# A change to a kernel

A Trainium2 kernel in Tile. Each change is traced through the code before it is run; then its result is given, and at the end why.

## The inputs

From the reference program:

~~~python
D_MODEL = 1024
BATCH = 1
SEQ = 256
DEPTH = 2
GRID_W = 64
CTX_LEN = 256
HEAD_DIM = 128
FNET_GROUPS = 4
FNET_GROUP_DIM = 64
FNET_WIDTH = FNET_GROUPS * FNET_GROUP_DIM
GQA_Q_HEADS = 6
GQA_KV_HEADS = 2
GQA_GROUP = GQA_Q_HEADS // GQA_KV_HEADS
AB_IN_WIDTH = FNET_WIDTH + (GQA_Q_HEADS + 2 * GQA_KV_HEADS) * HEAD_DIM
AB_OUT_WIDTH = FNET_WIDTH + GQA_Q_HEADS * HEAD_DIM
ROPE_THETA = 10000.0
Q_BLOCK = 128
NA_HEADS = 8
NA_WIDTH = NA_HEADS * HEAD_DIM
NA_KH = 8
NA_KW = 16
NA_ROWS_PER_BLOCK = Q_BLOCK // GRID_W
NEG_INF = -1e30
N_EXPERTS = 64
TOP_K = 8
EXPERT_DIM = 256
SHARED_DIM = 256
ROUTE_SCALE = 2.5
MOE_BLOCK = 128
DN_ALPHA = (2 * DEPTH) ** 0.25
DN_BETA = (8 * DEPTH) ** -0.25
N_EVEN = (DEPTH + 1) // 2
N_ODD = DEPTH // 2
LN_EPS = 1e-6
RMS_EPS = 1e-6
kernel_name = "hybrid_fourier_gqa_natten_moe_deepnorm"
_drawn_inputs = setup_inputs
def setup_inputs(seed: int = 0) -> dict:
    key = jax.random.key(seed)
    ks = iter(jax.random.split(key, 32))
    D = D_MODEL
    def nrm(shape, scale):
        return jax.random.normal(next(ks), shape, jnp.float32) * scale
    return {
        "x": nrm((BATCH, SEQ, D), 1.0),
        "c": nrm((BATCH, D), 1.0),
        "ctx": nrm((BATCH, CTX_LEN, D), 1.0),
        "c_ctx": nrm((D,), 1.0),
        "w_mod": nrm((DEPTH, D, 6 * D), 0.5 * D ** -0.5),
        "b_mod": nrm((DEPTH, 6 * D), 0.02),
        "ln1_g": 1.0 + nrm((DEPTH, D), 0.05),
        "ln1_b": nrm((DEPTH, D), 0.02),
        "ln2_g": 1.0 + nrm((DEPTH, D), 0.05),
        "ln2_b": nrm((DEPTH, D), 0.02),
        "ab_w_in": nrm((N_EVEN, D, AB_IN_WIDTH), D ** -0.5),
        "ab_w_fnet": nrm((N_EVEN, FNET_GROUPS, FNET_GROUP_DIM, FNET_GROUP_DIM), FNET_GROUP_DIM ** -0.5),
        "ab_q_norm": 1.0 + nrm((N_EVEN, HEAD_DIM), 0.05),
        "ab_k_norm": 1.0 + nrm((N_EVEN, HEAD_DIM), 0.05),
        "ab_w_out": nrm((N_EVEN, AB_OUT_WIDTH, D), AB_OUT_WIDTH ** -0.5 * DN_BETA),
        "na_w_in": nrm((N_ODD, D, 3 * NA_WIDTH), D ** -0.5),
        "na_rpb": nrm((N_ODD, NA_HEADS, 2 * NA_KH - 1, 2 * NA_KW - 1), 0.5),
        "na_w_out": nrm((N_ODD, NA_WIDTH, D), NA_WIDTH ** -0.5 * DN_BETA),
        "moe_w_router": nrm((DEPTH, D, N_EXPERTS), D ** -0.5),
        "moe_bias": nrm((DEPTH, N_EXPERTS), 0.01),
        "moe_w_gate": nrm((DEPTH, N_EXPERTS, D, EXPERT_DIM), D ** -0.5),
        "moe_w_up": nrm((DEPTH, N_EXPERTS, D, EXPERT_DIM), D ** -0.5),
        "moe_w_down": nrm((DEPTH, N_EXPERTS, EXPERT_DIM, D), EXPERT_DIM ** -0.5 * DN_BETA),
        "sh_w_gate": nrm((DEPTH, D, SHARED_DIM), D ** -0.5),
        "sh_w_up": nrm((DEPTH, D, SHARED_DIM), D ** -0.5),
        "sh_w_down": nrm((DEPTH, SHARED_DIM, D), SHARED_DIM ** -0.5 * DN_BETA),
    }
def setup_inputs(seed=0):
    import zlib
    import numpy as np
    out = dict(_drawn_inputs(seed))
    spreads = {}
    factors = {'ctx': 3.64, 'ab_q_norm': 8.0, 'ab_k_norm': 8.0, 'na_rpb': 8.0}
    for name, (base, spread) in spreads.items():
        noise = np.random.default_rng([zlib.crc32(name.encode()), seed]).standard_normal(out[name].shape)
        drawn = base * np.exp(spread * noise) if base else spread * noise
        out[name] = __import__('jax').numpy.asarray(drawn.astype(out[name].dtype))
    for name, factor in factors.items():
        out[name] = (out[name] * factor).astype(out[name].dtype)
    return out
~~~

## The kernel

This version passes the check below. Parts that the changes do not touch are left out, as marked.

~~~python
# ... lines 1 to 5 stand in the diff
from concourse import mybir
from concourse.bass import ds
from concourse._compat import with_exitstack
F32 = mybir.dt.float32
F32R = mybir.dt.float32r
BF = mybir.dt.bfloat16
I32 = mybir.dt.int32
AF = mybir.ActivationFunctionType
OP = mybir.AluOpType
AX = mybir.AxisListType
PSUM = bass.MemoryType.PSUM
DRAM = bass.MemoryType.DRAM
D = 1024
NTOK = 256
HD = 128
NE = 64
NJ = 8
FF = 256
ALPHA = 4.0 ** 0.25
EPS = 1e-6
SCALE = HD ** -0.5
RSCALE = 2.5
FAR = 4096.0
MAXB = 96
NK4 = 13
GRP = 2
SG = 8
class Plan:
    def __init__(self, layer):
        self.rank, self.cap, self.jobs = [], [], []
        if layer == 0:
            self.ahead = 3
            self.tail = 0
            by = {}
            d = self.ahead
            for lanes, n in ((5, 2), (4, 6), (3, 25), (2, 27), (1, 1)):
                by[lanes] = list(range(d, d + n))
# ... lines 43 to 54 stand in the diff
                k = min(range(3), key=lambda i: (done[i] + 0.5) / n[i])
                done[k] += 1
                if k == 0:
                    self.single(self.col(by[4].pop(0), 4))
                elif k == 1:
                    a, b, c = self.col(by[3].pop(0), 3), self.col(by[3].pop(0), 3), self.col(by[2].pop(0), 2)
                    self.jobs.append([(a, 0, 3, 0), (b, 3, 1, 0)])
                    self.jobs.append([(b, 0, 2, 32), (c, 2, 2, 0)])
                else:
                    self.pair(by[2].pop(0), by[2].pop(0))
            a, b = self.col(by[3].pop(0), 3), self.col(by[1].pop(0), 1)
            self.jobs.append([(a, 0, 3, 0), (b, 3, 1, 0)])
        else:
            self.ahead = 4
            self.pair(0, 1)
            self.pair(2, 3)
            big, rest = list(range(4, 9)), list(range(9, 63))
            for k in range(32):
                if k % 6 == 2:
                    self.single(self.col(big.pop(0), 4))
                elif rest:
                    self.pair(rest.pop(0), rest.pop(0))
            while rest:
                self.pair(rest.pop(0), rest.pop(0))
            self.single(self.col(63, 4))
        assert sorted(self.rank) == list(range(NE))
    def col(self, rank, lanes):
        self.rank.append(rank)
        self.cap.append(32 * lanes)
        return len(self.rank) - 1
    def single(self, c):
        self.jobs.append([(c, 0, 4, 0)])
    def pair(self, r0, r1):
        self.jobs.append([(self.col(r0, 2), 0, 2, 0), (self.col(r1, 2), 2, 2, 0)])
PLANS = [Plan(0), Plan(1)]
NJOB = [len(p.jobs) for p in PLANS]
@with_exitstack
def tile_block(ctx: ExitStack, tc: tile.TileContext, I, out):
    nc = tc.nc
    V, A, G, T, S = nc.vector, nc.scalar, nc.gpsimd, nc.tensor, nc.sync
    const = ctx.enter_context(tc.tile_pool(name="const", bufs=1))
    wp = ctx.enter_context(tc.tile_pool(name="wp", bufs=1))
    keep = ctx.enter_context(tc.tile_pool(name="keep", bufs=1))
    pp = ctx.enter_context(tc.tile_pool(name="pp", bufs=8, space=PSUM))
    dp = ctx.enter_context(tc.tile_pool(name="dp", bufs=1, space=DRAM))
    def bank(dt=F32):
        return pp.tile([128, 512], dt, name="bank", tag="bank")
    def w16(shape, name="w16", dt=F32):
        return wp.tile(shape, dt, name=name, tag="w16", bufs=4)
    def w8(shape, name="w8"):
        return wp.tile(shape, F32, name=name, tag="w8", bufs=3)
    def k4(shape, name="k4", dt=F32):
        return keep.tile(shape, dt, name=name, tag="k4", bufs=NK4)
    def k2(shape, name="k2", dt=F32):
        return keep.tile(shape, dt, name=name, tag="k2", bufs=5)
    def t8(shape, name="t8", dt=F32R):
        return keep.tile(shape, dt, name=name, tag="t8", bufs=4)
# ... lines 112 to 119 left out
        T.matmul(p, xh, wh, start=first, stop=False)
        T.matmul(p, xl, wh, start=False, stop=False)
        T.matmul(p, xh, wl, start=False, stop=last)
    class Stream:
        def __init__(self, ahead):
            self.items, self.n_load, self.n_work, self.ahead = [], 0, 0, ahead
        def add(self, load, work):
            self.items.append([load, work, None])
        def tick(self, n=1):
            for _ in range(n):
                if self.n_work == len(self.items):
                    return
                while self.n_load < min(self.n_work + self.ahead, len(self.items)):
                    it_ = self.items[self.n_load]
                    it_[2] = it_[0]()
                    self.n_load += 1
                it_ = self.items[self.n_work]
# ... lines 137 to 139 left out
        def drain(self):
            self.tick(len(self.items))
    ident = const.tile([128, 128], F32, name="ident")
    S.dma_start(ident, I["ident"])
    xt = []
    for t in range(4):
        x = k4([128, D], f"x{t}")
        src = I["x"] if t < 2 else I["ctx"]
        S.dma_start(x, src[0, (t % 2) * 128:(t % 2) * 128 + 128, :])
        xt.append(x)
    acc = {}
    cc = const.tile([16, 128], F32, name="cc")
    S.dma_start(cc[0:8], I["c"].rearrange("o (j p) -> (o j) p", p=128))
    S.dma_start(cc[8:16], I["c_ctx"].rearrange("(j p) -> j p", p=128))
    it = const.tile([128, 512], F32, name="it")
    G.iota(it, pattern=[[1, 512]], base=-int(FAR), channel_multiplier=0, allow_small_or_imprecise_dtypes=True)
    ib = const.tile([128, 160], BF, name="ib")
# ... lines 157 to 159 left out
    pid = const.tile([128, 1], F32, name="pid")
    G.iota(pid, pattern=[[1, 1]], base=0, channel_multiplier=1, allow_small_or_imprecise_dtypes=True)
    dif = k2([128, 128], "dif")
    G.iota(dif, pattern=[[1, 128]], base=0, channel_multiplier=-1, allow_small_or_imprecise_dtypes=True)
    ub = const.tile([128, 128], BF, name="ub")
    V.tensor_scalar(ub, dif, 0.0, None, op0=OP.is_gt)
    uinc = const.tile([64, 64], F32, name="uinc")
    V.tensor_scalar(uinc, dif[:64, :64], 0.0, None, op0=OP.is_ge)
    onesb = const.tile([128, 128], BF, name="onesb")
    V.memset(onesb, 1.0)
# ... lines 170 to 173 left out
    rkc, rko, capr, jmask = [], [], [], []
    for l, pl in enumerate(PLANS):
        r = const.tile([64, 2], F32, name=f"rkc{l}")
        V.tensor_scalar(r[:, 0:1], pid[:64], pl.ahead - 0.5, float(NE), op0=OP.is_gt, op1=OP.mult)
        V.tensor_scalar(r[:, 1:2], pid[:64], pl.ahead - 0.5, 1e6, op0=OP.is_lt, op1=OP.mult)
        V.tensor_sub(r[:, 1:2], r[:, 1:2], pid[:64])
        rkc.append(r)
    sel = const.tile([128, 2], F32, name="sel")
    S.dma_start(sel, I["sel"])
# ... lines 183 to 185 left out
    T.transpose(b0[:, :16], cc, ident[:16, :16])
# ... lines 187 to 190 left out
    def columns(src, name):
        t = const.tile([8, 128], F32, name=name + "r")
        S.dma_start(t, src.rearrange("(j p) -> j p", p=128))
        p = bank()
        T.transpose(p[:, :8], t, ident[:8, :8])
# ... lines 196 to 203 left out
    def mod_columns(l, raw, s, p):
        m = k2([128, 512], "mods")
# ... lines 206 to 210 left out
    def mod_bias(l):
        return columns(I["b_mod"][l, 0:D], f"bsh{l}"), columns(I["b_mod"][l, D:2 * D], f"bsc{l}")
    def mod_affine(l, raw, bsh, bsc):
        a = const.tile([128, NJ, 2], F32, name=f"acol{l}")
        b = const.tile([128, NJ, 2], F32, name=f"bcol{l}")
        V.tensor_add(b, raw[:, 0], bsh[:, :, None].to_broadcast([128, NJ, 2]))
        V.tensor_scalar(bsc, bsc, 1.0, None, op0=OP.add)
        V.tensor_add(a, raw[:, 1], bsc[:, :, None].to_broadcast([128, NJ, 2]))
        if l:
            g = columns(I["ln2_g"][l - 1], f"lg{l}")
            be = columns(I["ln2_b"][l - 1], f"lb{l}")
            tb = const.tile([128, NJ, 2], F32, name=f"tb{l}")
            V.tensor_mul(tb, a, be[:, :, None].to_broadcast([128, NJ, 2]))
            V.tensor_add(b, b, tb)
            V.tensor_mul(a, a, g[:, :, None].to_broadcast([128, NJ, 2]))
        acol[l], bcol[l] = a, b
    MODROW = {"g1": 0, "B2": 1, "A2": 2, "g2": 3, "lg": 4, "lb": 5}
    mwt = I["w_mod"].rearrange("l (j p) n -> l p j n", p=128)
    def mod_stream(st, l, slices, mp, raw=None):
        stt = {}
        def finish():
# ... lines 232 to 235 left out
            for sx in range(2):
                r = slice(8 * sx, 8 * sx + 8)
                G.dma_start(bm[r], I["b_mod"][l, 2 * D:].rearrange("(q j p) -> j q p", q=4, p=128))
                for q, nm in enumerate(("ln1_g", "ln1_b")):
                    G.dma_start(ln[r, q], I[nm][l].rearrange("(j p) -> j p", p=128))
            V.tensor_add(m, m, bm)
            V.tensor_scalar(m[:, 2], m[:, 2], 1.0, None, op0=OP.add)
# ... lines 243 to 245 left out
            V.tensor_scalar(ln, ln, ALPHA, None, op0=OP.mult)
# ... lines 247 to 277 left out
    def modrow(l, nm, s):
        return rows(rowsd[l, MODROW[nm], s], 128)
# ... lines 280 to 300 left out
    def softmax(p, nk, mixp, scale, bias=None):
        ps = k2([128, 512], "ps")
# ... lines 303 to 321 left out
    def project(w, out_mm, tick, n=4):
        ps = [bank() for _ in range(n)]
        for jj in range(0, NJ, 2):
# ... lines 325 to 358 left out
    def mixer_ab(mp, st, raw1):
# ... lines 360 to 378 left out
        for q, nm in enumerate(("ab_q_norm", "ab_k_norm")):
# ... lines 380 to 422 left out
        for n in (2, 1, 0):
            ps = project(ws[n], token_major(h), lambda: (st.tick(2), pend.pop(0)() if pend else None))
            for t in range(4):
# ... lines 426 to 429 left out
                elif n == 2:
                    A.copy(vf[1][:, t], ps[t][:, 256:])
                A.copy(pj[:, :nh * 128], ps[t][:, c0:c0 + nh * 128])
                pend.append(lambda pj=pj, t=t, n=n, nh=nh: heads(pj[:, :nh * 128], t, int(n == 2), (0, 2, 6)[n], nh))
        for f in pend:
            f()
        yh, yl = [[t8([128, 4, 512], "yT") for _ in range(2)] for _ in range(2)]
        dft = k4([128, 2, 512], "dft")
        S.dma_start(dft, I["dft"].rearrange("(t p) n -> p t n", p=128))
        cd = mp.tile([64, 2, 64], F32, name="cd")
        G.dma_start(cd, I["dftc"].rearrange("k a b -> a k b"))
        wf = mp.tile([64, 4, 64], F32, name="wf")
        G.dma_start(wf, I["ab_w_fnet"][0].rearrange("g a b -> a g b"))
# ... lines 443 to 474 left out
        def attend(h, s, t, ps):
# ... lines 476 to 479 left out
            transpose_P(ps, n * 128, PT, t * 128)
# ... lines 481 to 486 left out
            j, sl = 2 + h, slice(s * 256, s * 256 + 256)
            split(yh[j // 4][:, j % 4, sl], yl[j // 4][:, j % 4, sl], p[:, :256])
        units = [(h, s, t) for h in (2, 3, 4, 5, 0, 1) for s in range(2) for t in range(2)]
        extra = {2: lambda: fourier_a(0), 5: lambda: fourier_b(0), 8: lambda: fourier_a(1), 11: lambda: fourier_b(1)}
        sms = {}
        for i in range(len(units) + 2):
            if i < len(units):
                sms[i] = score(*units[i])
# ... lines 495 to 497 left out
            if i >= 2:
                attend(*units[i - 2], sms.pop(i - 2))
        return (lambda q, j, sl: (yh, yl)[q][j // 4][:, j % 4, sl]), wo
    def mixer_na(mp):
        W = I["na_w_in"][0].rearrange("(j p) n -> p j n", p=128)
        def load(c):
            w = w16([128, NJ, 512])
            S.dma_start(w, W[:, :, c * 512:c * 512 + 512])
# ... lines 506 to 508 left out
        for t in range(2):
            b = w8([128, 8, 256], name="bias")
            S.dma_start(b, I["na_bias"][t])
            bt.append(b)
        h = make_hT(1)
        yT = [k4([128, 4, 256], "yT") for _ in range(2)]
        kv, qT = {}, {}
        def fill(n, tick):
            kv[n] = w16([128, 8, 512], "kv")
            qT[n] = k4([128, 4, 256], "qT")
            wk, wq, wv = ws.pop(n)
            ps = project(wk, channel_major(h, 512), tick)
            for i in range(4):
                A.copy(kv[n][:, i], ps[i])
            if n == 0:
                ws[1] = [load(3)]
            ps = project(wq, channel_major(h, 256), tick)
            for i in range(4):
                A.activation(qT[n][:, i], ps[i][:, :256], AF.Copy, scale=SCALE)
            if n == 0:
                ws[1].append(load(1))
            ps = project(wv, token_major(h), tick)
            for i in range(4):
                A.copy(kv[n][:, 4 + i], ps[i])
            if n == 0:
                ws[1].append(load(5))
# ... lines 535 to 539 left out
        def attend(n, hh, t, ps):
# ... lines 541 to 543 left out
            transpose_P(ps, 512, PT, t * 128)
# ... lines 545 to 550 left out
        def attention(n):
            units = [(n, hh, t) for hh in range(4) for t in range(2)]
            sms = {}
            for i in range(len(units) + 2):
                if i < len(units):
                    sms[i] = score(*units[i])
                if i >= 2:
                    attend(*units[i - 2], sms.pop(i - 2))
                yield
        fill(0, lambda: None)
        g = attention(0)
        fill(1, lambda: next(g, None))
        for _ in g:
            pass
        wo = []
        for n in range(2):
            w = w16([128, NJ, 512])
            S.dma_start(w, I["na_w_out"][0].rearrange("(j p) n -> p j n", p=128)[:, :, n * 512:n * 512 + 512])
            wo.append(w)
# ... lines 570 to 573 left out
        pos_ = [[bank(), bank()] for _ in range(2)]
        todo = [(t, n, j) for t in range(2) for n in range(2) for j in range(4)]
        for _ in attention(1):
            for _ in range(2):
                if todo:
                    part(*todo.pop(0))
        for a_ in todo:
            part(*a_)
        def out_of(t):
            for n in range(2):
                for j in range(4, 8):
                    part(t, n, j)
            return pos_[t]
        return out_of
    def norm_h2(l, t, ps, rw_, mp):
        g1, A2, B2, lg, lb = rw_
        x = xt[t]
        for n in range(2):
            sl = slice(n * 512, n * 512 + 512)
            tmp = k2([128, 512], "tmp")
            V.tensor_mul(tmp, ps[n], g1[:, sl])
            V.scalar_tensor_tensor(x[:, sl], x[:, sl], ALPHA, tmp, op0=OP.mult, op1=OP.add)
        normalize(x, mp)
        h2 = k4([128, D], "h2")
        V.tensor_mul(h2, x, A2)
        hp = k4([128, NJ, 128], "hp")
        V.tensor_add(hp.rearrange("t j p -> t p j"), h2.rearrange("t (p j) -> t p j", j=NJ),
                     B2.rearrange("t (p j) -> t p j", j=NJ))
        G.tensor_mul(x, x, lg)
        G.tensor_add(x, x, lb)
        S.dma_start(h2d[t * 128:t * 128 + 128, :], hp.rearrange("t j p -> t (j p)"))
        if l == 0:
            S.dma_start(xd[t * 128:t * 128 + 128, :], x)
        return hp
    def transpose_h2(hp):
        hT = k4([128, NJ, 128], "h2T")
        for q in range(2):
            p = bank()
            for j in range(4):
                T.transpose(p[:, j * 128:j * 128 + 128], hp[:, q * 4 + j], ident)
            A.copy(hT[:, q * 4:q * 4 + 4], p.rearrange("p (j q) -> p j q", j=4))
        return hT
    h2d = dp.tile([512, D], F32, name="h2d")
    xd = dp.tile([512, D], F32, name="xd")
    def moe(l, out_of, nt, mp):
        n2 = nt * 128
        pl = PLANS[l]
        NS = pl.ahead
        def load_gu(g_ap, u_ap):
            w = w16([128, 2, NJ, FF])
            S.dma_start(w[:, 0], g_ap.rearrange("o (p j) n -> p (o j) n", j=NJ))
            S.dma_start(w[:, 1], u_ap.rearrange("o (p j) n -> p (o j) n", j=NJ))
            return w
        def load_dn(d_ap):
# ... lines 628 to 637 stand in the diff
        S.dma_start(cst, I[f"cols{l}"])
        jm = mp.tile([128, NJOB[l], 3], F32, name="jm")
        S.dma_start(jm, I[f"jmask{l}"])
        rw = k2([128, NJ, NE], "rw")
        S.dma_start(rw, I["moe_w_router"][l].rearrange("(p j) n -> p j n", j=NJ))
        rb = mp.tile([128, NE], F32, name="rb")
        S.dma_start(rb, bass.AP(tensor=I["moe_bias"].tensor, offset=I["moe_bias"][l].offset, ap=[[0, 128], [1, NE]]))
        sh = []
        for nm in ("sh_w_gate", "sh_w_up"):
            w = w8([128, NJ, FF])
            S.dma_start(w, I[nm][l].rearrange("(p j) n -> p j n", j=NJ))
            sh.append(w)
        shared = [[lambda j: sh[0][:, j, :], lambda j: sh[1][:, j, :]], load_dn(I["sh_w_down"][l:l + 1])]
        M = mp.tile([128, nt, NE], BF, name="M")
        wT = k2([64, 4, 128], "wT")
        h2T = []
        def route(t, hp):
            h2T.append(transpose_h2(hp))
# ... lines 656 to 662 stand in the diff
            t8_ = mp.tile([128, 8], F32, name="t8_", tag="t8_", bufs=2)
            V.max(out=t8_, in_=se)
            mr = mp.tile([128, NE], F32, name="mr", tag="mr")
            V.match_replace(out=mr, in_to_replace=t8_, in_values=se, imm_value=-1e30)
            V.tensor_tensor(M[:, t], mr, se, op=OP.not_equal)
            ss = mp.tile([128, 2], F32, name="ss", tag="ss", bufs=2)
# ... lines 669 to 714 stand in the diff
                o = p[:, t * NE:t * NE + NE]
                for u in range(t):
                    T.matmul(o, onesb, m[:, u], start=u == 0, stop=False)
# ... lines 718 to 733 stand in the diff
        tok = mp.tile([128, njob], F32, name="tok")
        idx = mp.tile([128, njob], I32, name="idx")
        def slot_info(sl, w_, t_, i_):
            V.reduce_sum(w_, sl[:, :, 0:3], axis=AX.X)
            V.tensor_add(t_, sl[:, :, 3], sl[:, :, 4])
            V.tensor_scalar(i_, t_, FAR, None, op0=OP.add)
        def slots(j0):
            j1 = min(j0 + SG, njob)
            n = j1 - j0
            p = bank()
            for j in range(j0, j1):
                c0 = min(sg_[0] for sg_ in jobs[j])
                for t in range(nt):
                    oh = mp.tile([128, 128], BF, name="oh", tag="oh", bufs=3)
                    for c, lane, m, off in jobs[j]:
                        V.tensor_scalar(oh[:, 32 * lane:32 * (lane + m)], ib[:, off:off + 32 * m], pos[:, t, c:c + 1],
# ... lines 750 to 755 stand in the diff
                         jm[:, j0:j1, None, :].to_broadcast([128, n, 5, 3]))
            V.reduce_sum(sl[:, :n], sm[:, :n], axis=AX.X)
            slot_info(sl[:, :n], wsl[:, j0:j1], tok[:, j0:j1], idx[:, j0:j1])
        def act(p, w):
            a = mp.tile([128, FF], F32, name="a", tag="k1", bufs=4)
            s = mp.tile([128, FF], F32, name="s", tag="k1", bufs=4)
            A.activation(s, p[:, :FF], AF.Silu)
            V.scalar_tensor_tensor(a, s, w, p[:, FF:], op0=OP.mult, op1=OP.mult)
            return a
        def act_T(a, passes):
            pt = bank()
            for j in range(2):
                T.transpose(pt[:, j * 128:j * 128 + 128], a.rearrange("s (p j) -> s j p", j=2)[:, j], ident)
            src = pt[:, :256].rearrange("p (j s) -> p j s", j=2)
            if passes == 4:
                aT = mp.tile([128, 2, 128], F32, name="aT", tag="k1", bufs=4)
                A.copy(aT, src)
                return aT
            hl = [mp.tile([128, 2, 128], F32R, name="aT" + n, tag="k1", bufs=4) for n in "hl"]
            split(hl[0], hl[1], src)
            return hl
        def act_mul(p, w, passes):
            return act_T(act(p, w), passes)
        def segments(segs):
            if len(segs) == 1:
                return [(0, slice(0, 128), {})]
            out = []
            for k, (c, lane, m, off) in enumerate(segs):
                w = 2 if all(sg_[1] % 2 == 0 and sg_[2] % 2 == 0 for sg_ in segs) else 1
                for i in range(lane, lane + m, w):
                    out.append((k, slice(32 * i, 32 * (i + w)), {"tile_position": (0, 32 * i)}))
            return out
        def gate_up(xT, ws, segs):
            p = bank()
            for q in range(len(ws[0][0])):
                c = slice(0, 512) if len(ws[0][0]) == 1 else slice(q * FF, q * FF + FF)
                for j in range(NJ):
                    for k, sl, kw in segments(segs):
                        T.matmul(p[sl, c], xT[:, j, sl], ws[k][0][q](j), start=j == 0, stop=j == NJ - 1, **kw)
            return p
        def down(aT, ws, segs):
            ps = []
            for n in range(2):
                p = bank()
                for j in range(2):
                    for k, sl, kw in segments(segs):
                        T.matmul(p[sl], aT[:, j, sl], ws[k][1][:, j, n * 512:n * 512 + 512], start=j == 0,
                                 stop=j == 1, **kw)
                ps.append(p)
            return ps
        def gate_up3(x, w):
            p = bank()
            for jj in range(0, NJ, 2):
                wh, wl = w_parts([128, 2, 2, FF], w[2][:, :, jj:jj + 2, :])
                for j in range(2):
                    J = jj + j
                    mm3(p, x[0][:, J, :], x[1][:, J, :], wh[:, :, j, :], wl[:, :, j, :], J == 0, J == NJ - 1)
            return p
        def down3(aT, w):
            ps = [bank(), bank()]
            for j in range(2):
                wh, wl = w_parts([128, D], w[1][:, j, :])
                for n in range(2):
# ... lines 819 to 831 stand in the diff
        def gather(x, idx_col):
            G.indirect_dma_start(out=x, out_offset=None, in_=h2d[:n2, :],
                                 in_offset=bass.IndirectOffsetOnAxis(ap=idx_col, axis=0),
                                 bounds_check=n2 - 1, oob_is_err=False)
        def slots_T(x, passes):
            if passes == 3:
                xT = [k4([128, NJ, 128], "xT", F32R) for _ in range(2)]
            else:
                xT = k4([128, NJ, 128], "xT")
            for q in range(2):
                p = bank()
                for j in range(4):
                    T.transpose(p[:, j * 128:j * 128 + 128], x[:, (q * 4 + j) * 128:(q * 4 + j) * 128 + 128], ident)
                src = p.rearrange("p (j s) -> p j s", j=4)
                if passes == 3:
                    split(xT[0][:, q * 4:q * 4 + 4], xT[1][:, q * 4:q * 4 + 4], src)
                else:
                    A.copy(xT[:, q * 4:q * 4 + 4], src)
            return xT
        def place(ps, t_col):
            yy = t8([128, 2, D], "yy")
            ss = k2([128, 512], "ss", F32R)
            for n in range(2):
                r = slice(n * 512, n * 512 + 512)
                split(yy[:, 0, r], yy[:, 1, r], ps[n])
            V.tensor_scalar(ss[:, :n2], it[:, :n2], t_col, None, op0=OP.is_equal)
            return yy, ss
        def scatter(grp):
            for t in range(nt):
                for n in range(2):
                    r = slice(n * 512, n * 512 + 512)
                    p = bank()
                    for k, (yy, ss) in enumerate(grp):
                        for q in range(2):
                            T.matmul(p, ss[:, t * 128:t * 128 + 128], yy[:, q, r], start=k == 0 and q == 0,
# ... lines 867 to 873 stand in the diff
        p = bank()
        for t in range(nt):
            T.matmul(p[:NE, 0:1], OV[:, t], onesb[:, 0:1], start=t == 0, stop=t == nt - 1)
        tm = mp.tile([64, 4], F32, name="tm")
        for k in range(4):
            V.tensor_scalar(tm[:, k:k + 1], p[:NE, 0:1], k * 128.0, None, op0=OP.is_gt)
        V.reduce_sum(rk[:, 3:4], tm, axis=AX.X)
        p = bank()
        T.matmul(p[:NE, 0:1], uinc, rk[:, 3:4], start=True, stop=True)
        T.matmul(p[:, 1:2], onesf[:NE, :], rk[:, 3:4], start=True, stop=True)
        V.tensor_copy(rk[:, 4:5], p[:NE, 0:1])
        V.tensor_sub(rk[:, 5:6], rk[:, 4:5], rk[:, 3:4])
        nbk = mp.tile([1, 1], I32, name="nbk")
        V.tensor_copy(nbk, p[0:1, 1:2])
        ind = k2([64, 2, MAXB], "ind")
        for k in range(2):
            V.tensor_scalar(ind[:, k], i96, rk[:, 4 + k:5 + k], None, op0=OP.is_ge)
        V.tensor_sub(ind[:, 1], ind[:, 1], ind[:, 0])
        p = bank()
        T.matmul(p[:, 0:MAXB], rk[:, 2:3].to_broadcast([64, 128]), ind[:, 1], start=True, stop=True)
        T.matmul(p[:, 128:128 + MAXB], rk[:, 3:4].to_broadcast([64, 128]), ind[:, 0], start=True, stop=True)
        T.matmul(p[:, 256:256 + MAXB], pid[:64].to_broadcast([64, 128]), ind[:, 1], start=True, stop=True)
        blk = mp.tile([1, 2, MAXB], I32, name="blk")
        V.tensor_copy(blk[:, 0], p[0:1, 0:MAXB])
        V.tensor_copy(blk[:, 1], p[0:1, 256:256 + MAXB])
        nbase = mp.tile([128, MAXB], F32, name="nbase")
        V.tensor_scalar(nbase, it[:, :MAXB], FAR, None, op0=OP.add)
        V.tensor_sub(nbase, nbase, p[:, 128:128 + MAXB])
        V.tensor_scalar(nbase, nbase, 128.0, None, op0=OP.mult)
        passes = [3 if l == 0 and len(sg_) == 1 else 4 for sg_ in jobs]
        for j in range(2):
# ... lines 905 to 917 stand in the diff
                if j + 2 < njob:
                    gather(xgs[j % 2], idx[:, j + 2:j + 3])
                if j + 1 < njob:
                    xT = slots_T(xgs[(j + 1) % 2], passes[j + 1])
                for _ in range(n_piece // 2):
                    next(sc, None)
                aT = act_T(a, passes[j])
# ... lines 925 to 932 stand in the diff
                        pass
                    sc, grp = scatter(grp), []
            for _ in sc:
                pass
        n_blk = nc.values_load(nbk[0:1, 0:1], min_val=0, max_val=MAXB)
        with tc.For_i(0, n_blk) as i:
            ecol = mp.tile([1, 2], I32, name="ecol", tag="ecol")
            V.tensor_copy(ecol, blk[:, :, ds(i, 1)].rearrange("a b c -> a (b c)"))
            e = ds(S.value_load(ecol[:, 0:1], min_val=0, max_val=NE - 1), 1)
            r = ds(V.value_load(ecol[:, 1:2], min_val=0, max_val=NE - 1), 1)
            wg = load_gu(I["moe_w_gate"][l, e], I["moe_w_up"][l, e])
            w = [[lambda j: wg[:, :, j, :]], load_dn(I["moe_w_down"][l, e])]
            pc = mp.tile([128, nt], F32, name="pc", tag="pc")
            V.tensor_scalar(pc, opos[:, :, r].rearrange("p t o -> p (t o)"), nbase[:, ds(i, 1)], None,
                            op0=OP.subtract)
            wc = mp.tile([128, nt, 5], BF, name="wc", tag="wc")
            V.tensor_copy(wc, wt[:, :, r, :].rearrange("p t o k -> p t (o k)"))
            p = bank()
            for t in range(nt):
                oh = mp.tile([128, 128], BF, name="oh", tag="oh", bufs=3)
                V.tensor_scalar(oh, ib[:, :128], pc[:, t:t + 1], None, op0=OP.is_equal)
                T.matmul(p[:, :5], oh, wc[:, t, :], start=t == 0, stop=t == nt - 1)
            w1 = mp.tile([128, 1], F32, name="w1", tag="w1")
            t1 = mp.tile([128, 1], F32, name="tk1", tag="tk1")
            i1 = mp.tile([128, 1], I32, name="i1", tag="i1")
# ... lines 958 to 961 left out
            p = gate_up(slots_T(xgs[0], 4), [w], [0])
            for _ in scatter([place(down(act_mul(p, w1, 4), [w], [0]), t1)]):
                pass
    def finish(l, nt, mp):
        for t in range(nt):
            if l == 0:
                xt[t] = k4([128, D], f"xr{t}")
                S.dma_start(xt[t], xd[t * 128:t * 128 + 128, :])
            x = xt[t]
            if t % 2 == 0:
                g2 = modrow(l, "g2", t // 2)
# ... lines 973 to 975 left out
    def ln2_affine(l):
        lg, lb = rows(I["ln2_g"][l], 128), rows(I["ln2_b"][l], 128)
        for t in range(2):
            G.tensor_mul(xt[t], xt[t], lg)
            G.tensor_add(xt[t], xt[t], lb)
# ... lines 981 to 983 left out
    mp = mix0.enter_context(tc.tile_pool(name="mix0", bufs=1))
# ... lines 985 to 987 left out
    def out0(t):
        ps = [bank(), bank()]
        sl = slice(t * 128, t * 128 + 128)
        for j in range(NJ):
            for n in range(2):
                mm3(ps[n], yT(0, j, sl), yT(1, j, sl), wo[n][0][:, j], wo[n][1][:, j], j == 0, j == NJ - 1)
        return ps
    mix0.close()
    with tc.tile_pool(name="moe0", bufs=1) as mp:
        moe(0, out0, 4, mp)
        finish(0, 4, mp)
    with tc.tile_pool(name="mix1", bufs=1) as mp:
        out1 = mixer_na(mp)
        ln2_affine(0)
    with tc.tile_pool(name="moe1", bufs=1) as mp:
# ... lines 1003 to 1005 left out
        for t in range(2):
            S.dma_start(out[0, t * 128:t * 128 + 128, :], xt[t])
def _shape_constants():
    c = {"ident": np.eye(128, dtype=np.float32)}
# ... lines 1010 to 1013 left out
    for l, pl in enumerate(PLANS):
# ... lines 1015 to 1018 left out
        m = np.zeros((128, len(pl.jobs), 3), np.float32)
        for j, segs in enumerate(pl.jobs):
            c0 = min(s[0] for s in segs)
            for col, lane, n, _ in segs:
                m[32 * lane:32 * (lane + n), j, col - c0] = 1.0
# ... lines 1024 to 1029 left out
    for h, pos in ((0, t // 64), (1, t % 64)):
        ang = (pos.astype(np.float32)[:, None] * inv).astype(np.float64)
# ... lines 1032 to 1055 left out
_INS = ["x", "c", "ctx", "c_ctx", "w_mod", "b_mod", "ln1_g", "ln1_b", "ln2_g", "ln2_b", "ab_w_in", "ab_w_fnet",
        "ab_q_norm", "ab_k_norm", "ab_w_out", "na_w_in", "na_w_out", "moe_w_router", "moe_bias", "moe_w_gate",
        "moe_w_up", "moe_w_down", "sh_w_gate", "sh_w_up", "sh_w_down"]
def kernel(**inputs):
    import concourse.bacc as bacc
    from concourse.bass_utils import run_bass_kernel_spmd
# ... lines 1062 to 1065 left out
    arrays, I = {}, {}
    for n, a in host.items():
        arrays[f"in_{n}_dram"] = a
        I[n] = nc.dram_tensor(f"in_{n}_dram", a.shape, mybir.dt.from_np(a.dtype), kind="ExternalInput").ap()
    out = nc.dram_tensor("out_0_dram", (1, NTOK, D), F32, kind="ExternalOutput").ap()
    with tile.TileContext(nc) as tc:
        tile_block(tc, I, out)
    r = run_bass_kernel_spmd(nc, [arrays], core_ids=[0])
    return r.results[0]["out_0_dram"]
~~~

## The check

Each version is built for the chip and then run in the instruction-level simulator with its race detector on. The run must end, and the outputs must be finite and agree with the reference within bounds. A version can fail by a data race, a semaphore race, a deadlock, NaN or inf, wrong values, a read of memory that it has not written, or a refusal by the build. The simulator fills memory that was never written with NaN and refuses most reads of bytes that still belong to an earlier tile. Tile gives a tile its slot at its first write; tiles of one tag take their slots in the order in which the code first writes them, while other ready work may be reordered; a deadlock over slots is found when the kernel is built. The race detector takes semaphore waits and drains, with what follows from them, as order. Queue order serves between TensorE's matmuls and transposes, except in the row-tile case below; on another engine it does not order a compute instruction's write after an earlier compute instruction's read, whatever the distance. It also counts as data races, when nothing orders them, two engines on one PSUM bank and 32-partition quadrant, reads included; two matmuls from different row tiles of one tiling mode into one bank and quadrant; and two Pool instructions in which different Q7 cores both read or both write the same 16 partitions, the cores being counted from each operand's start partition. A wait on an engine's compute instruction covers its earlier compute instructions. Most reads of SBUF or PSUM bytes last written under another tensor's name are refused, padding included.

## Change 1, to the kernel above

~~~diff
--- before.py
+++ after.py
@@ -1,5 +1,6 @@
 import math
 from contextlib import ExitStack
+from itertools import chain
 import numpy as np
 import concourse.bass as bass
 import concourse.tile as tile
@@ -43,12 +44,11 @@
                 d += n
             for e in range(self.ahead):
                 self.single(self.col(e, 4))
-            a, b = (self.col(by[5].pop(0), 5) for _ in range(2))
-            c = self.col(by[2].pop(), 2)
-            self.single(a)
-            self.single(b)
-            self.jobs.append([(a, 0, 1, 128), (b, 1, 1, 128), (c, 2, 2, 0)])
-            units = [["big"] * 6, ["trio"] * 12, ["pair"] * 7]
+            for _ in range(2):
+                a, b = self.col(by[5].pop(0), 5), self.col(by[3].pop(0), 3)
+                self.single(a)
+                self.jobs.append([(a, 0, 1, 128), (b, 1, 3, 0)])
+            units = [["big"] * 6, ["trio"] * 11, ["pair"] * 8]
             n = [len(u) for u in units]
             done = [0, 0, 0]
             for _ in range(sum(n)):
@@ -628,10 +628,8 @@
             w = w8([128, 2, D])
             S.dma_start(w, d_ap.rearrange("o (p j) n -> p (o j) n", j=2))
             return w
-        def expert(r):
-            e = slice(r, r + 1)
-            if r >= NS:
-                e = ds(S.value_load(ordi[0:1, r:r + 1], min_val=0, max_val=NE - 1), 1)
+        def expert(c):
+            e = ds(S.value_load(ordi[0:1, c:c + 1], min_val=0, max_val=NE - 1), 1)
             w = load_gu(I["moe_w_gate"][l, e], I["moe_w_up"][l, e])
             return [[lambda j, w=w: w[:, :, j, :]], load_dn(I["moe_w_down"][l, e]), w]
         cst = mp.tile([128, 2, NE], F32, name="cst")
@@ -656,7 +654,7 @@
             p = bank()
             for j in range(NJ):
                 T.matmul(p[:, :NE], h2T[t][:, j], rw[:, j, :], start=j == 0, stop=j == NJ - 1)
-            sg = mp.tile([128, NE], F32, name="sg", tag="sg")
+            sg = mp.tile([128, NE], F32, name="sg", tag="sg", bufs=2)
             A.activation(sg, p[:, :NE], AF.Sigmoid)
             se = mp.tile([128, NE], F32, name="se", tag="se")
             V.tensor_add(se, sg, rb)
@@ -669,46 +667,20 @@
             V.scalar_tensor_tensor(sg, sg, 1.0, M[:, t], op0=OP.mult, op1=OP.mult, accum_out=ss[:, 0:1])
             V.reciprocal(ss[:, 1:2], ss[:, 0:1])
             V.tensor_scalar(sg, sg, ss[:, 1:2], RSCALE, op0=OP.mult, op1=OP.mult)
-            p = bank()
-            T.transpose(p[:NE, :128], sg, ident)
+            sgs[t] = sg
+        def route_T(t):
+            p = bank()
+            T.transpose(p[:NE, :128], sgs.pop(t), ident)
             A.copy(wT[:, t], p[:NE, :128])
-        hps = {}
-        rw_ = {}
-        lgb = [modrow(l, nm, 0) for nm in ("lg", "lb")]
+        sgs = {}
+        rk = mp.tile([64, 8], F32, name="rk")
+        ordi = mp.tile([1, 64], I32, name="ordi")
+        wt = mp.tile([128, nt, NE + 2, 5], BF, name="wt")
+        pos = mp.tile([128, nt, NE], F32, name="pos")
+        V.memset(wt[:, :, NE:, :], 0.0)
         for t in range(nt):
-            if t % 2 == 0:
-                rw_ = [modrow(l, nm, t // 2) for nm in ("g1", "A2", "B2")] + lgb
-            ps = out_of(t)
-            if t:
-                route(t - 1, hps.pop(t - 1))
-            hps[t] = norm_h2(l, t, ps, rw_, mp)
-        route(nt - 1, hps.pop(nt - 1))
-        rk = mp.tile([64, 8], F32, name="rk")
-        p = bank()
-        for t in range(nt):
-            T.matmul(p[:NE, 0:1], M[:, t], onesb[:, 0:1], start=t == 0, stop=t == nt - 1)
-        V.scalar_tensor_tensor(rk[:, 0:1], p[:NE, 0:1], rkc[l][:, 0:1], rkc[l][:, 1:2], op0=OP.mult, op1=OP.add)
-        p = bank()
-        T.transpose(p[:NE, :NE], rk[:, 0:1].to_broadcast([64, 64]), ident[:64, :64])
-        perm = mp.tile([64, 64], F32, name="perm")
-        gt = perm
-        V.tensor_scalar(gt, p[:NE, :NE], rk[:, 0:1], None, op0=OP.is_gt)
-        V.reduce_sum(rk[:, 1:2], gt, axis=AX.X)
-        V.tensor_scalar(perm, cst[:64, 0], rk[:, 1:2], None, op0=OP.is_equal)
-        p = bank()
-        T.matmul(p[0:1, 0:64], pid[:64], perm, start=True, stop=True)
-        T.matmul(p[:64, 64:65], perm, pid[:64], start=True, stop=True)
-        ordi = mp.tile([1, 64], I32, name="ordi")
-        V.tensor_copy(ordi, p[0:1, 0:64])
-        V.tensor_copy(rk[:, 2:3], p[:64, 64:65])
-        wt = mp.tile([128, nt, NE + 2, 5], BF, name="wt")
-        wr = k2([128, nt, NE], "wr")
-        pos = mp.tile([128, nt, NE], F32, name="pos")
-        p = bank()
-        for t in range(nt):
-            T.matmul(p[:, t * NE:t * NE + NE], wT[:, t], perm, start=True, stop=True)
-        V.tensor_copy(wr, p[:, :nt * NE].rearrange("p (t e) -> p t e", t=nt))
-        V.tensor_scalar(M, wr, 0.0, None, op0=OP.is_gt)
+            V.tensor_copy(wt[:, t, :NE, 3], pid.to_broadcast([128, NE]))
+            V.memset(wt[:, t, :NE, 4], t * 128.0 - FAR)
         def running(dst, m):
             p = bank()
             for t in range(nt):
@@ -718,16 +690,39 @@
                 T.matmul(o, ub, m[:, t], start=t == 0, stop=True)
             V.scalar_tensor_tensor(dst, p[:, :nt * NE].rearrange("p (t e) -> p t e", t=nt), 1.0, m,
                                    op0=OP.add, op1=OP.mult)
-        running(pos, M)
-        V.memset(wt[:, :, NE:, :], 0.0)
-        V.tensor_copy(wt[:, :, :NE, 0], wr)
-        V.tensor_sub(wr, wr, wt[:, :, :NE, 0])
-        V.tensor_copy(wt[:, :, :NE, 1], wr)
-        V.tensor_sub(wr, wr, wt[:, :, :NE, 1])
-        V.tensor_copy(wt[:, :, :NE, 2], wr)
-        for t in range(nt):
-            V.tensor_copy(wt[:, t, :NE, 3], pid.to_broadcast([128, NE]))
-            V.memset(wt[:, t, :NE, 4], t * 128.0 - FAR)
+        def ranks():
+            p = bank()
+            for t in range(nt):
+                T.matmul(p[:NE, 0:1], M[:, t], onesb[:, 0:1], start=t == 0, stop=t == nt - 1)
+            V.scalar_tensor_tensor(rk[:, 0:1], p[:NE, 0:1], rkc[l][:, 0:1], rkc[l][:, 1:2], op0=OP.mult, op1=OP.add)
+            route_T(nt - 1)
+            yield
+            p = bank()
+            T.transpose(p[:NE, :NE], rk[:, 0:1].to_broadcast([64, 64]), ident[:64, :64])
+            perm = mp.tile([64, 64], F32, name="perm")
+            V.tensor_scalar(perm, p[:NE, :NE], rk[:, 0:1], None, op0=OP.is_gt)
+            V.reduce_sum(rk[:, 1:2], perm, axis=AX.X)
+            V.tensor_scalar(perm, cst[:64, 0], rk[:, 1:2], None, op0=OP.is_equal)
+            yield
+            p = bank()
+            T.matmul(p[0:1, 0:64], pid[:64], perm, start=True, stop=True)
+            T.matmul(p[:64, 64:65], perm, pid[:64], start=True, stop=True)
+            V.tensor_copy(ordi, p[0:1, 0:64])
+            V.tensor_copy(rk[:, 2:3], p[:64, 64:65])
+            wr = k2([128, nt, NE], "wr")
+            p = bank()
+            for t in range(nt):
+                T.matmul(p[:, t * NE:t * NE + NE], wT[:, t], perm, start=True, stop=True)
+            V.tensor_copy(wr, p[:, :nt * NE].rearrange("p (t e) -> p t e", t=nt))
+            V.tensor_scalar(M, wr, 0.0, None, op0=OP.is_gt)
+            V.tensor_copy(wt[:, :, :NE, 0], wr)
+            V.tensor_sub(wr, wr, wt[:, :, :NE, 0])
+            V.tensor_copy(wt[:, :, :NE, 1], wr)
+            V.tensor_sub(wr, wr, wt[:, :, :NE, 1])
+            V.tensor_copy(wt[:, :, :NE, 2], wr)
+            yield
+            running(pos, M)
+            yield
         jobs = pl.jobs
         njob = len(jobs)
         wsl = mp.tile([128, njob], F32, name="wsl")
@@ -750,6 +745,8 @@
                                         None, op0=OP.is_equal)
                     T.matmul(p[:, (j - j0) * 15:(j - j0) * 15 + 15], oh, wt[:, t, c0:c0 + 3, :],
                              start=t == 0, stop=t == nt - 1)
+                if j < j1 - 1:
+                    yield
             sm = mp.tile([128, SG, 5, 3], F32, name="sm", tag="sm", bufs=1)
             sl = mp.tile([128, SG, 5], F32, name="sl", tag="sl", bufs=1)
             V.tensor_mul(sm[:, :n], p[:, :n * 15].rearrange("p (j c k) -> p j k c", c=3, k=5),
@@ -819,13 +816,49 @@
                     r = slice(n * 512, n * 512 + 512)
                     mm3(ps[n], aT[0][:, j, :], aT[1][:, j, :], wh[:, r], wl[:, r], j == 0, j == 1)
             return ps
-        slots(0)
         one = onesf[:, 0:1]
-        for t in range(nt):
-            aT = act_mul(gate_up(h2T[t], [shared], [0]), one, 4)
+        def shared_expert(t):
+            p = gate_up(h2T[t], [shared], [0])
+            a = act(p, one)
+            yield
+            aT = act_T(a, 4)
+            yield
             acc[t] = k4([128, D], f"acc{t}")
             for n, p in enumerate(down(aT, [shared], [0])):
                 V.tensor_copy(acc[t][:, n * 512:n * 512 + 512], p)
+        hps = {}
+        rw_ = {}
+        lgb = [modrow(l, nm, 0) for nm in ("lg", "lb")]
+        for t in range(nt):
+            if t % 2 == 0:
+                rw_ = [modrow(l, nm, t // 2) for nm in ("g1", "A2", "B2")] + lgb
+            ps = out_of(t)
+            if t:
+                route(t - 1, hps.pop(t - 1))
+            if t > 1:
+                route_T(t - 2)
+            hps[t] = norm_h2(l, t, ps, rw_, mp)
+        if nt > 1:
+            route_T(nt - 2)
+        have = {}
+        for c in range(min(NS, 4)):
+            w = load_gu(I["moe_w_gate"][l, c:c + 1], I["moe_w_up"][l, c:c + 1])
+            have[c] = [[lambda j, w=w: w[:, :, j, :]], None, w]
+        fill = (x for t in range(nt) for x in chain(shared_expert(t), [None]))
+        for _ in range(2 if nt == 4 else 1):
+            next(fill)
+        route(nt - 1, hps.pop(nt - 1))
+        next(fill)
+        next(fill)
+        for _ in ranks():
+            next(fill, None)
+        g = slots(0)
+        for _ in g:
+            pass
+        for c in have:
+            have[c][1] = load_dn(I["moe_w_down"][l, c:c + 1])
+        for _ in fill:
+            pass
         xgs = [k4([128, D], f"xg{i}") for i in range(2)]
         for x in xgs:
             V.memset(x, 0.0)
@@ -867,7 +900,7 @@
                                      stop=k == len(grp) - 1 and q == 1)
                     V.tensor_add(acc[t][:, r], acc[t][:, r], p)
                     yield
-        OV = mp.tile([128, nt, NE], BF, name="OV")
+        OV = M
         opos = mp.tile([128, nt, NE], F32, name="opos")
         V.tensor_tensor(OV, pos, cst[:, None, 1].to_broadcast([128, nt, NE]), op=OP.is_gt)
         running(opos, OV)
@@ -905,13 +938,14 @@
             gather(xgs[j], idx[:, j:j + 1])
         grp, sc = [], iter(())
         n_piece = -(-2 * nt // GRP)
-        have = {}
+        more = iter(())
         with tc.manual_schedule(engines={mybir.EngineType.SP, mybir.EngineType.PE}):
             xT = slots_T(xgs[0], passes[0])
             for j in range(njob):
                 segs = jobs[j]
-                have = {c: have.get(c) or expert(c) for c in sorted(sg_[0] for sg_ in segs)} | \
-                    {c: w for c, w in have.items() if any(c == sg_[0] for jj in jobs[j:] for sg_ in jj)}
+                for sg_ in segs:
+                    if sg_[0] not in have:
+                        have[sg_[0]] = expert(sg_[0])
                 ws = [have[sg_[0]] for sg_ in segs]
                 p = gate_up3(xT, ws[0]) if passes[j] == 3 else gate_up(xT, ws, segs)
                 a = act(p, wsl[:, j:j + 1])
@@ -925,8 +959,9 @@
                 for _ in range(n_piece - n_piece // 2):
                     next(sc, None)
                 ps = down3(aT, ws[0]) if passes[j] == 3 else down(aT, ws, segs)
-                if j % SG == SG // 2 and j - j % SG + SG < njob:
-                    slots(j - j % SG + SG)
+                if j % SG == 0 and j + SG < njob:
+                    more = slots(j + SG)
+                next(more, None)
                 grp.append(place(ps, tok[:, j:j + 1]))
                 if len(grp) == GRP or j == njob - 1:
                     for _ in sc:
~~~

### Trace

1. The diff in order.
 - An import of `chain`.
 - `Plan(0)`: each five-lane expert now shares a job with a three-lane one; the trio and pair counts change.
 - `expert(c)` always uses `ordi`.
 - `sg` gets two buffers, and its transpose moves to `route_T`.
 - `rk`, `ordi`, `wt`, `pos` are made earlier, and the constants of `wt` are written earlier.
 - Ranking moves into the generator `ranks()`.
 - `slots` becomes a generator that yields after each job but the last, holding one bank and writing `wsl`, `tok`, `idx` at its end.
 - The shared expert becomes a generator. The order of routing, weight prefetch (tags w16, w8) and fill work changes.
 - `OV = M`.
 - In the job loop, `have` persists, and `slots(j + SG)` starts at `j % SG == 0` with one `next(more, None)` per job.

2. Plan counts. Ranks for layer 0: 3 ahead, 2 of five lanes, 6 of four, 25 of three, 27 of two, 1 of one. The new code takes two of three lanes first, 22 in 11 trios and one at the end, which is 25. Two-lane ones are 11 + 16 = 27. Jobs are 3 + 4 + 6 + 22 + 8 + 1 = 44. The new job `[(a, 0, 1, 128), (b, 1, 3, 0)]` has b − a = 1, inside the three columns of the mask, and `ib[:, 128:160]` lies within 160 columns. In `segments` the width is 1, so it writes quadrants 0 to 3 as column tiles of one full row span. Each quadrant has its own `start`, and the Trainium skill's PSUM page treats quadrants of a bank as independent for the written bits. The assertion on ranks holds.

3. Prefetch. Are columns 0 to `ahead` − 1 really experts 0 to `ahead` − 1? `rkc` gives those the keys 1e6 − pid, so rank equals expert, and the columns are created in that order in both layers. The four `load_gu` tiles come after the last `out_of`, so the tag w16 is freed by work earlier in the code. This place closes.

4. Could the w8 tag deadlock? Its three slots hold `sh[0]`, `sh[1]` and the shared down weight. In layer 0, fill items are three per token tile, 12 in all. Two run before `route(3)`, two after, four in `ranks()`, so four remain when `have[c][1] = load_dn(...)` is written. Those loads wait for slots that the last shared-expert steps free. Those steps run on TensorE, ScalarE and VectorE and need no SP transfer, so blocked SP loads do not hold them. In layer 1 the fourth `load_dn` waits for the first job's `down`, which depends on `have[0]` and `have[1]` only. No cycle shows in the printed lines; how `manual_schedule` treats the earlier SP load is not printed, so nothing is rested on it.

5. Fill order. `shared_expert(t)` reads `h2T[t]`. For four tiles, item 1 and 2 use tile 0 before `route(3)`; tile 3 starts at item 10, after it. For two tiles, one item precedes `route(1)` and tile 1 starts at item 4, inside `ranks()`. Every `h2T` entry exists when used. `route_T` runs for tiles 0 to nt − 2 before the last route, and `route_T(nt - 1)` runs inside `ranks()` before `wT[:, t]` is read; two `sg` buffers suffice for the two live tiles.

6. `OV = M`. M is rewritten from `wr`, read by `running(pos, M)`, then overwritten by the comparison of `pos` with the caps. `running(pos, M)` is complete in the code before that, and Tile orders the overwrite behind the readers. No later line needs the old mask.

7. Does `slots(0)` finish before its results are used? `for _ in g: pass` exhausts it, so columns 0 to 7 of `wsl`, `tok`, `idx` are written before `gather(xgs[j], idx[:, j:j + 1])` for jobs 0 and 1. That closes.

8. The next group by hand. At job 0, `more = slots(8)`, with j0 = 8 and j1 = 16. The generator yields while its own j is below 15, so 7 yields, and the eighth `next` runs the tail with `slot_info(..., idx[:, j0:j1])`. The calls fall thus: job 0 handles slot job 8, job 1 handles 9, job 6 handles 14, job 7 handles 15 and then writes `idx[:, 8:16]`.

9. When is `idx[:, 8:9]` first read? The body holds `if j + 2 < njob: gather(xgs[j % 2], idx[:, j + 2:j + 3])`, before `act_T`, `down` and `next(more, None)`. At job 6 that is `idx[:, 8:9]`, one whole job before the writer. At job 7 it is `idx[:, 9:10]`, still ahead of that job's `next(more, None)`. The removed code ran `slots(8)` whole at job 4, two jobs ahead of job 6; the new pacing loses that lead.

10. Could the scheduler move the write in front of the read? The write stands later in the code, so Tile takes it as a write after a read and places it behind the gather. Does any other line write those columns? `idx = mp.tile([128, njob], I32, name="idx")` has only `slot_info` as its writer in this loop; `slots(0)` covers columns 0 to 7 alone. So the gather's offset operand is bytes not yet written under the name `idx`: either never written, thus the NaN fill, or left by a tile of the `mix0` pool that used the space earlier. The check refuses both.

11. What if the read were let through? With `oob_is_err=False`, a NaN bit pattern read as an index would be beyond `n2 - 1` and the rows skipped, leaving the rows of job 6 in `xgs[0]`, so job 8 would compute on the wrong tokens. That would be a finite error, behind the first one. The same fault recurs at jobs 14, 22 and so on, and in layer 1. By contrast `wsl` and `tok` for job 8 are read in job 8, after the tail in job 7; those two are in time.

12. The held bank. `slots` keeps one PSUM bank over eight jobs. The passing kernel keeps four banks in `pos_` through an attention pass that takes many more, so slots come from those free, and the loop's other banks fit in seven. No stall follows from the printed lines.

13. Weighing. The plan, prefetch, fill order and mask reuse hold up. The gather of `idx[:, 8:9]` at job 6 precedes its only writer at job 7 on every schedule. The forecast is a read of memory that the kernel has not written, with wrong values as the second possibility if such a read were tolerated.

Verdict before the run: it reads memory that it has not written, or goes out of bounds (chance of passing: 3 in 100).

### Result

The version read memory that it had not written, or went out of bounds.

~~~text
RuntimeError: Attempt to read data for sbuf tensor idx_1904 (id: 312) accessed memory that's potentially conflicting with
  - bmt_1724 (line 235, id: 274)
~~~

## Trying a fix

Step 9 found it: `idx_1904` (id 312) is read by the job-6 gather while its bytes last belonged to `bmt_1724` (id 274, line 235, left out). Group 8 must finish by job 5; two `next(more, None)` steps per job finish it at job 3 and keep the interleaving.

~~~diff
--- before.py
+++ after.py
@@ -962,5 +962,6 @@
                 if j % SG == 0 and j + SG < njob:
                     more = slots(j + SG)
-                next(more, None)
+                for _ in range(2):
+                    next(more, None)
                 grp.append(place(ps, tok[:, j:j + 1]))
                 if len(grp) == GRP or j == njob - 1:
~~~

Eight steps now fall two each in jobs 0 to 3, so `idx[:, 8:16]` is written before the gather of job 6; later groups repeat this, and the short last groups finish sooner. The held bank is released earlier. The three `oh` buffers rotate under two steps per job, in code order. What remains is a fault hidden behind the first, in the new plan, the prefetched weights or the values. Chance of passing: 85 in 100.

The patched version passed the check.

The pass confirms that two steps per job bring the writer of `idx` ahead of its reader; the patched version was not run on a chip. The patch cures the fault in both layers, since both use this loop. It gives up part of the spreading: a full group is built over four jobs, and the other four of each eight carry no slot work. No other printed read comes before its group's tail.

## Why change 1 failed

The rule comes from the check: most reads of bytes last written under another tensor's name are refused, this gather's among them, so the tail of `slots` has to stand in the code before the earliest gather that reads its columns. Before the change, the whole call in the middle of each group of eight jobs ensured that. On a chip (not run) the gather would take leftover bytes as row indices, as the code's order shows; job 8 would then most likely work on wrong rows.

The trace in hindsight. Steps 8 and 9 decided it, and they hold. Step 3's "four `load_gu` tiles" holds in layer 1 only: with `range(min(NS, 4))` and `self.ahead = 3`, layer 0 loads three, which changes nothing in its argument. Step 10 also foresaw the leftover of an earlier tile, which the message shows. Its pool, `mix0`, is likely; the lines that create that tile are left out.

Step 12's "the loop's other banks fit in seven" was asserted without a count, and step 4 left `manual_schedule` open. The patched version keeps both the prefetch and the held bank, for four jobs instead of eight, and its pass settles these, with that shorter hold, for the build and the simulator. The failing version was also built, so its hold of eight jobs raised no slot deadlock. The wrong rows of step 11 were conditional and no run shows them; the patched version lacks that early read.

To carry over. When a block that ran whole becomes a generator advanced once per trip, count the calls until its tail writes its results, and compare that trip with the earliest prefetch that reads them, not only with the trip that consumes them.
